# Transformer layer: two gated FFNs, conv and state-space mixer, cross-attention

A Trainium2 kernel in Tile, and a series of changes to it. Each change is traced through the code, then its result is given.

The kernel keeps activations transposed, as eight tiles `h[k]` of 128 features by 512 tokens, and runs a gated FFN, a mixer, a cross-attention and a second FFN that ends in the final norm. `load_w` brings each weight block in by DMA and splits it into float32r parts `hi` and `lo`, and `job` issues three matmuls per contraction block into a PSUM tile of tag `pj`. The RMS factor `r` is formed by `rms` and multiplied in after the projection, since it depends only on the token. In the mixer, the loop over `g` runs `ssd_state`, `ssd_out` and `norm_y` for eight heads at a time and adds the projected group into `yb`. Order between engines comes from the reads and writes of the tiles, and a tile of a tag gets its slot at its first write, once an earlier holder has no reader left.

## The inputs

The reference program's inputs, by name, type and shape:

~~~text
x: float32 [1, 512, 1024]
mem: float32 [1, 256, 1024]
ffn1_norm: float32 [1, 1024]
ffn1_w_gate_up: float32 [1, 1024, 5632]
ffn1_w_down: float32 [1, 2816, 1024]
mix_norm: float32 [1, 1024]
w_in: float32 [1, 1024, 10272]
conv_a_w: float32 [1, 3, 1024]
w_out_a: float32 [1, 1024, 1024]
ssm_conv_w: float32 [1, 4, 3072]
ssm_conv_b: float32 [1, 3072]
ssm_dt_bias: float32 [1, 32]
ssm_a_log: float32 [1, 32]
ssm_d: float32 [1, 32]
ssm_norm: float32 [1, 2048]
w_out_ssm: float32 [1, 2048, 1024]
w_mix_out: float32 [1, 1024, 1024]
xattn_norm: float32 [1, 1024]
mem_norm: float32 [1, 1024]
w_q: float32 [1, 1024, 1024]
w_kv: float32 [1, 1024, 2048]
w_o_x: float32 [1, 1024, 1024]
ffn2_norm: float32 [1, 1024]
ffn2_w_gate_up: float32 [1, 1024, 5632]
ffn2_w_down: float32 [1, 2816, 1024]
final_norm: float32 [1024]
~~~

## The kernel

This version passes the check below.

~~~python
from contextlib import ExitStack
import numpy as np
import concourse.bass as bass
import concourse.tile as tile
from concourse import mybir
from concourse._compat import with_exitstack
F32 = mybir.dt.float32
F32R = mybir.dt.float32r
AF = mybir.ActivationFunctionType
ALU = mybir.AluOpType
AX = mybir.AxisListType
P = 128
T = 512
D = 1024
KD = D // P
FF = 2816
KF = FF // P
M = 256
NH = 32
NG = 4
NC = 4
EPS = 1e-6
COL = {}
_n = 0
for _name, _w in (("ffn1_norm", 8), ("mix_norm", 8), ("xattn_norm", 8), ("mem_norm", 8),
                  ("ffn2_norm", 8), ("final_norm", 8), ("ssm_norm", 16), ("conv_a", 24),
                  ("conv_w", 96), ("conv_b", 24), ("ssm_d", 16)):
    COL[_name] = _n
    _n += _w
NCOL = _n
@with_exitstack
def layer(ctx: ExitStack, tc: tile.TileContext, a, out):
    nc = tc.nc
    V, S, G, TE = nc.vector, nc.scalar, nc.gpsimd, nc.tensor
    cst = ctx.enter_context(tc.tile_pool(name="cst", bufs=1))
    wp = ctx.enter_context(tc.tile_pool(name="wp", bufs=1))
    hs_a = ExitStack()
    hp = hs_a.enter_context(tc.tile_pool(name="hp", bufs=1, side="right"))
    psp = ctx.enter_context(tc.tile_pool(name="psp", bufs=1, space=bass.MemoryType.PSUM))
    dram = ctx.enter_context(tc.tile_pool(name="dram", bufs=1, space=bass.MemoryType.DRAM))
    uid = [0]
    def nm(s):
        uid[0] += 1
        return f"{s}_{uid[0]}"
    def ps(tag="pj"):
        return psp.tile([P, T], F32, tag=tag, name=nm(tag), bufs=5 if tag == "pj" else 3)
    prm = cst.tile([P, NCOL], F32, tag="prm", name="prm")
    nc.sync.dma_start(out=prm, in_=a["prm"])
    h = [hp.tile([P, T], F32, tag=f"h{k}", name=f"h{k}") for k in range(KD)]
    xv = a["xT"].rearrange("(k p) t -> k p t", p=P)
    con = cst.tile([P, 3, P], F32, tag="con", name="con")
    ident, ones, triu = con[:, 0, :], con[:, 1, :], con[:, 2, :]
    eps = cst.tile([P, 1], F32, tag="eps", name="eps")
    V.memset(eps, EPS)
    ahead = []
    def pc(name, i):
        return prm[:, COL[name] + i:COL[name] + i + 1]
    def split(src, hi, lo):
        S.copy(out=hi, in_=src)
        V.tensor_tensor(out=lo, in0=src, in1=hi, op=ALU.subtract)
    def load_w(src, n, parts=1):
        if ahead:
            return ahead.pop(0)
        raw = wp.tile([P, 1024], F32, tag="wr", name=nm("wr"), bufs=3)
        hi = wp.tile([P, 1024], F32R, tag="wh", name=nm("wh"), bufs=3)
        lo = wp.tile([P, 1024], F32R, tag="wl", name=nm("wl"), bufs=3)
        for i in range(parts):
            c = slice(i * n // parts, (i + 1) * n // parts)
            nc.sync.dma_start(out=raw[:, c], in_=src[:, c])
            split(raw[:, c], hi[:, c], lo[:, c])
        return hi, lo
    def job(pt, w, xs, m=P):
        nk = len(xs)
        pieces = -(-nk // 8)
        per = -(-nk // pieces)
        for k0 in range(0, nk, per):
            k1 = min(nk, k0 + per)
            hi, lo = load_w(w[:, k0 * m:k1 * m], (k1 - k0) * m)
            for k in range(k0, k1):
                s_ = slice((k - k0) * m, (k - k0 + 1) * m)
                xh, xl = xs[k]
                TE.matmul(pt, hi[:, s_], xh, start=(k == 0), stop=False)
                TE.matmul(pt, hi[:, s_], xl, start=False, stop=False)
                TE.matmul(pt, lo[:, s_], xh, start=False, stop=(k == nk - 1))
    def gained(src, gname, k, pool, tag="u", bufs=8, n=T):
        hi = pool.tile([P, n], F32R, tag=tag + "h", name=nm("uh"), bufs=bufs)
        lo = pool.tile([P, n], F32R, tag=tag + "l", name=nm("ul"), bufs=bufs)
        g = pc(gname, k)
        S.activation(out=hi, in_=src, func=AF.Copy, scale=g)
        V.scalar_tensor_tensor(out=lo, in0=src, scalar=g, in1=hi, op0=ALU.mult, op1=ALU.subtract)
        return hi, lo
    def rms(tiles, n, pool, width, n_tok=T):
        nt = n_tok // P
        acc = None
        for k, t in enumerate(tiles):
            sq = pool.tile([P, T], F32, tag="sq", name=nm("sq"), bufs=3)[:, :n_tok]
            S.activation(out=sq, in_=t, func=AF.Square)
            if acc is None:
                acc = sq
            else:
                V.tensor_tensor(out=sq, in0=acc, in1=sq, op=ALU.add)
                acc = sq
        p1 = ps("ss")
        for c in range(nt):
            TE.matmul(p1[:, c:c + 1], acc[:, c * P:(c + 1) * P], ones[:, 0:1], start=True, stop=True)
        sd = pool.tile([P, 4], F32, tag="sd", name=nm("sd"), bufs=2)[:, :nt]
        S.activation(out=sd, in_=p1[:, :nt], func=AF.Sqrt, scale=1.0 / n, bias=eps)
        rc = pool.tile([P, 4], F32, tag="rc", name=nm("rc"), bufs=2)[:, :nt]
        V.reciprocal(out=rc, in_=sd)
        dg = pool.tile([P, T], F32, tag="sq", name=nm("dg"), bufs=3)[:, :n_tok]
        V.tensor_tensor(out=dg.rearrange("p (c t) -> p c t", c=nt),
                        in0=ident.unsqueeze(1).to_broadcast([P, nt, P]),
                        in1=rc.unsqueeze(2).to_broadcast([P, nt, P]), op=ALU.mult)
        p2 = ps("ss")
        TE.matmul(p2[:, :n_tok], ones, dg, start=True, stop=True)
        r = pool.tile([P, T], F32, tag="r", name=nm("r"), bufs=2)[:, :n_tok]
        S.copy(out=r, in_=p2[:, :n_tok])
        return r
    nc.sync.dma_start(out=h[0], in_=xv[0])
    first = [load_w(a["w_gu1"][0][:, :8 * P], 8 * P, 2)]
    for k in range(1, 3):
        nc.sync.dma_start(out=h[k], in_=xv[k])
    first.append(load_w(a["w_gu1"][KF][:, :8 * P], 8 * P))
    for k in range(3, KD):
        nc.sync.dma_start(out=h[k], in_=xv[k])
    nc.sync.dma_start(out=con, in_=a["con"].rearrange("p (a b) -> p a b", a=3))
    ahead.extend(first)
    up = ctx.enter_context(tc.tile_pool(name="up", bufs=1))
    wk = ctx.enter_context(tc.tile_pool(name="wk", bufs=1, reuse_waits="tile"))
    def ffn(gname, wgu, wd, fin=None):
        with tc.tile_pool(name=nm("fp"), bufs=1, reuse_waits="tile") as fp:
            u = [gained(h[k], gname, k, up) for k in range(KD)]
            s = []
            for ct in range(KF):
                pg, pu = ps(), ps()
                job(pg, wgu[ct], u)
                job(pu, wgu[KF + ct], u)
                if ct == 0:
                    r = rms(h, D, wk, 2)
                gt = fp.tile([P, T], F32, tag="gt", name=nm("gt"), bufs=2)
                V.tensor_tensor(out=gt, in0=pg, in1=r, op=ALU.mult)
                S.activation(out=gt, in_=gt, func=AF.Silu)
                V.tensor_tensor(out=gt, in0=pu, in1=gt, op=ALU.mult)
                hi = fp.tile([P, T], F32R, tag=f"sh{ct}", name=nm("sh"))
                lo = fp.tile([P, T], F32R, tag=f"sl{ct}", name=nm("sl"))
                split(gt, hi, lo)
                s.append((hi, lo))
            for ct in range(KD):
                if fin is not None and ct == KD - 1:
                    fin(fp, wd[ct], s, r)
                    break
                pd = ps()
                job(pd, wd[ct], s)
                dn = fp.tile([P, T], F32, tag="gt", name=nm("dn"), bufs=2)
                V.scalar_tensor_tensor(out=dn, in0=pd, scalar=0.5, in1=r, op0=ALU.mult,
                                       op1=ALU.mult)
                V.tensor_tensor(out=h[ct], in0=dn, in1=h[ct], op=ALU.add)
                if fin is not None:
                    emit(fp, ct)
    ffn("ffn1_norm", a["w_gu1"], a["w_d1"])
    mo = ctx.enter_context(ExitStack())
    mop = mo.enter_context(tc.tile_pool(name="mo", bufs=1, reuse_waits="tile"))
    yb = [mop.tile([P, T], F32, tag=f"yb{k}", name=f"yb{k}") for k in range(KD)]
    win = a["w_in"]
    u = [gained(h[k], "mix_norm", k, up) for k in range(KD)]
    r = rms(h, D, wk, 2)
    hd = dram.tile([KD, P, T], F32, tag="hd", name="hd")
    for k in range(KD):
        G.dma_start(out=hd[k], in_=h[k])
    hs_a.close()
    def proj(ct):
        p = ps()
        job(p, win[ct], u)
        return p
    def conv(wname, j0, ntap, acc, x):
        S.activation(out=acc, in_=x, func=AF.Copy, scale=pc(wname, j0 + ntap - 1))
        for j in range(ntap - 2, -1, -1):
            d = ntap - 1 - j
            V.scalar_tensor_tensor(out=acc[:, d:], in0=x[:, :T - d], scalar=pc(wname, j0 + j),
                                   in1=acc[:, d:], op0=ALU.mult, op1=ALU.add)
    with tc.tile_pool(name="mx", bufs=1, reuse_waits="tile") as mx:
        def mt(tag, bufs, shape=(P, T), dt=F32):
            return mx.tile(list(shape), dt, tag=tag, name=nm(tag), bufs=bufs)
        pdt = ps()
        job(pdt[0:NH, :], a["w_dt"], u, m=NH)
        dtT = mt("cv", 2)
        V.tensor_tensor(out=dtT[0:NH, :], in0=pdt[0:NH, :], in1=r[0:NH, :], op=ALU.mult)
        ptr = ps("ss")
        for c in range(NC):
            TE.transpose(ptr[:, c * NH:(c + 1) * NH], dtT[0:NH, c * P:(c + 1) * P], ident[0:NH, 0:NH])
        dtb = cst.tile([P, 2, P], F32, tag="dtb", name="dtb")
        nc.sync.dma_start(out=dtb, in_=a["dtb"].rearrange("p (a b) -> p a b", a=2))
        keep = cst.tile([P, 4, P], F32, tag="keep", name="keep")
        dt, acs, dte, eend = (keep[:, i, :] for i in range(4))
        tmp = mt("m", 2, (P, 8, P))
        v, e, t, t2, q, la, dend = (tmp[:, i, :] for i in range(7))
        V.tensor_tensor(out=v.rearrange("p (h c) -> p h c", c=NC),
                        in0=ptr[:, 0:P].rearrange("p (c h) -> p h c", c=NC),
                        in1=dtb[:, 0, :].rearrange("p (h c) -> p h c", c=NC), op=ALU.add)
        S.activation(out=e, in_=v, func=AF.Abs)
        S.activation(out=e, in_=e, func=AF.Exp, scale=-1.0)
        V.tensor_scalar(out=t, in0=e, scalar1=2.0, scalar2=None, op0=ALU.add)
        V.reciprocal(out=t, in_=t)
        V.tensor_tensor(out=t, in0=t, in1=e, op=ALU.mult)
        V.tensor_tensor(out=t2, in0=t, in1=t, op=ALU.mult)
        V.tensor_scalar(out=q, in0=t2, scalar1=2.0 / 17, scalar2=None, op0=ALU.mult)
        for n in range(15, 1, -2):
            V.scalar_tensor_tensor(out=q, in0=q, scalar=2.0 / n, in1=t2, op0=ALU.add, op1=ALU.mult)
        V.scalar_tensor_tensor(out=q, in0=q, scalar=2.0, in1=t, op0=ALU.add, op1=ALU.mult)
        V.scalar_tensor_tensor(out=dt, in0=v, scalar=0.0, in1=q, op0=ALU.max, op1=ALU.add)
        S.activation(out=la, in_=dtb[:, 1, :], func=AF.Exp)
        V.scalar_tensor_tensor(out=la, in0=dt, scalar=-1.0, in1=la, op0=ALU.mult, op1=ALU.mult)
        pa = ps("ss")
        TE.matmul(pa[:, 0:P], triu, la, start=True, stop=True)
        TE.matmul(pa[:, P:2 * P], ones, la, start=True, stop=True)
        S.copy(out=acs, in_=pa[:, 0:P])
        V.tensor_tensor(out=dend, in0=pa[:, P:2 * P], in1=acs, op=ALU.subtract)
        S.activation(out=dend, in_=dend, func=AF.Exp)
        S.activation(out=eend, in_=pa[:, P:2 * P], func=AF.Exp)
        V.tensor_tensor(out=dte, in0=dend, in1=dt, op=ALU.mult)
        pt = ps("ss")
        TE.transpose(pt[:, 0:P], acs, ident)
        S.copy(out=dend, in_=pt[:, 0:P])
        acd = dram.tile([NH * NC, P], F32, tag="acd", name="acd")
        G.dma_start(out=acd, in_=dend)
        hc = lambda x: x.rearrange("p (h c) -> p h c", c=NC)
        acs3, dt3, dte3, eend3 = hc(acs), hc(dt), hc(dte), hc(eend)
        def xbc(ci, tag, bufs):
            p = proj(40 + ci)
            x = mt("cx", 2)
            V.tensor_tensor(out=x, in0=p, in1=r, op=ALU.mult)
            acc = mt("cv", 2)
            conv("conv_w", 4 * ci, 4, acc, x)
            o = mt(tag, bufs)
            S.activation(out=o, in_=acc, func=AF.Silu, bias=pc("conv_b", ci))
            return o
        acd_h = acd.rearrange("(h c) l -> h (c l)", c=NC)
        def ssd_in(g):
            bt = xbc(16 + g, "bt", 2)
            ct = xbc(20 + g, "ct", 2)
            return bt, ct, [xbc(4 * g + i, "xs", 8) for i in range(4)]
        def ssd_state(g, bt, ct, xs):
            hs = slice(8 * g, 8 * g + 8)
            pcb = ps("ss")
            for c in range(NC):
                cs = slice(c * P, (c + 1) * P)
                TE.matmul(pcb[:, cs], bt[:, cs], ct[:, cs], start=True, stop=True)
            cb = mt("cb", 1)
            V.tensor_tensor(out=cb.rearrange("p (c l) -> p c l", c=NC),
                            in0=pcb.rearrange("p (c l) -> p c l", c=NC),
                            in1=triu.unsqueeze(1).to_broadcast([P, NC, P]), op=ALU.mult)
            pbt = ps("ss")
            for c in range(NC - 1):
                cs = slice(c * P, (c + 1) * P)
                TE.transpose(pbt[:, cs], bt[:, cs], ident)
            btok = mt("btok", 1)
            S.copy(out=btok[:, :3 * P], in_=pbt[:, :3 * P])
            xdt, prev = [], []
            for c in range(NC):
                cs = slice(c * P, (c + 1) * P)
                px = ps("ss")
                for i in range(4):
                    TE.transpose(px[:, i * P:(i + 1) * P], xs[i][:, cs], ident)
                px3 = px.rearrange("p (h q) -> p h q", h=8)
                xd = mt("xdt", 4)
                V.tensor_tensor(out=xd.rearrange("p (h q) -> p h q", h=8), in0=px3,
                                in1=dt3[:, hs, c].unsqueeze(2).to_broadcast([P, 8, 64]), op=ALU.mult)
                xdt.append(xd)
                if c < NC - 1:
                    xe = mt("xe", 2)
                    V.tensor_tensor(out=xe.rearrange("p (h q) -> p h q", h=8), in0=px3,
                                    in1=dte3[:, hs, c].unsqueeze(2).to_broadcast([P, 8, 64]),
                                    op=ALU.mult)
                    pst = ps("ss")
                    TE.matmul(pst, btok[:, cs], xe, start=True, stop=True)
                    st = mt("prev", 3)
                    if c == 0:
                        S.copy(out=st, in_=pst)
                    else:
                        V.tensor_tensor(out=st.rearrange("p (h q) -> p h q", h=8),
                                        in0=prev[-1].rearrange("p (h q) -> p h q", h=8),
                                        in1=eend3[:, hs, c].unsqueeze(2).to_broadcast([P, 8, 64]),
                                        op=ALU.mult)
                        V.tensor_tensor(out=st, in0=pst, in1=st, op=ALU.add)
                    prev.append(st)
            return cb, xdt, prev
        def gate_z(g):
            zs = []
            for i in range(4):
                pz = proj(24 + 4 * g + i)
                z = mt("z", 4)
                V.tensor_tensor(out=z, in0=pz, in1=r, op=ALU.mult)
                S.activation(out=z, in_=z, func=AF.Silu)
                zs.append(z)
            return zs
        def ssd_out(g, ct, xs, cb, xdt, prev):
            yg = []
            for i in range(4):
                h0 = 8 * g + 2 * i
                m = mt("m", 2, (P, 2, NC, P))
                G.dma_start(out=m.rearrange("p h c l -> p (h c l)"),
                            in_=acd[h0 * NC:(h0 + 2) * NC, :].rearrange("a l -> (a l)")
                            .partition_broadcast(P))
                ea = mt("ea", 2)
                for hh in range(2):
                    G.dma_start(out=ea[64 * hh:64 * hh + 64, :],
                                in_=acd_h[h0 + hh].partition_broadcast(64))
                S.activation(out=ea, in_=ea, func=AF.Exp)
                for hh in range(2):
                    for c in range(NC):
                        sc = acs[:, (h0 + hh) * NC + c:(h0 + hh) * NC + c + 1]
                        V.tensor_scalar(out=m[:, hh, c, :], in0=m[:, hh, c, :], scalar1=sc,
                                        scalar2=sc, op0=ALU.min, op1=ALU.subtract)
                S.activation(out=m, in_=m, func=AF.Exp)
                for hh in range(2):
                    V.tensor_tensor(out=m[:, hh], in0=m[:, hh],
                                    in1=cb.rearrange("p (c l) -> p c l", c=NC), op=ALU.mult)
                yd = ps("ss")
                for c in range(NC):
                    cs = slice(c * P, (c + 1) * P)
                    for hh in range(2):
                        q0 = (2 * i + hh) * 64
                        TE.matmul(yd[64 * hh:64 * hh + 64, cs], xdt[c][:, q0:q0 + 64], m[:, hh, c, :],
                                  start=True, stop=True)
                yo = ps("ss")
                for c in range(1, NC):
                    cs = slice(c * P, (c + 1) * P)
                    TE.matmul(yo[:, cs], prev[c - 1][:, i * P:(i + 1) * P], ct[:, cs],
                              start=True, stop=True)
                V.tensor_tensor(out=ea[:, P:], in0=yo[:, P:], in1=ea[:, P:], op=ALU.mult)
                y = mt("yg", 4)
                V.scalar_tensor_tensor(out=y, in0=xs[i], scalar=pc("ssm_d", 4 * g + i), in1=yd,
                                       op0=ALU.mult, op1=ALU.add)
                V.tensor_tensor(out=y[:, P:], in0=y[:, P:], in1=ea[:, P:], op=ALU.add)
                yg.append(y)
            return yg
        def norm_y(g, yg, zs):
            for i in range(4):
                V.tensor_tensor(out=yg[i], in0=yg[i], in1=zs[i], op=ALU.mult)
            rg = rms(yg, 512, wk, 2)
            yn = []
            for i in range(4):
                V.scalar_tensor_tensor(out=yg[i], in0=yg[i], scalar=pc("ssm_norm", 4 * g + i),
                                       in1=rg, op0=ALU.mult, op1=ALU.mult)
                hi, lo = mt("ynh", 4, dt=F32R), mt("ynl", 4, dt=F32R)
                split(yg[i], hi, lo)
                yn.append((hi, lo))
            return yn
        nxt = ssd_in(0)
        for g in range(NG):
            bt, ct, xs = nxt
            cb, xdt, prev = ssd_state(g, bt, ct, xs)
            zs = gate_z(g)
            yn = norm_y(g, ssd_out(g, ct, xs, cb, xdt, prev), zs)
            if g < NG - 1:
                nxt = ssd_in(g + 1)
            else:
                sgb = []
                for k in range(KD):
                    p = proj(72 + k)
                    t = mt("xs", 8)
                    V.tensor_tensor(out=t, in0=p, in1=r, op=ALU.mult)
                    S.activation(out=t, in_=t, func=AF.Sigmoid)
                    sgb.append(t)
            for k in range(KD):
                p = ps()
                job(p, a["w_os"][k][:, g * 512:(g + 1) * 512], yn)
                if g == 0:
                    S.copy(out=yb[k], in_=p)
                else:
                    V.tensor_tensor(out=yb[k], in0=p, in1=yb[k], op=ALU.add)
                if g == NG - 1:
                    V.tensor_tensor(out=yb[k], in0=yb[k], in1=sgb[k], op=ALU.mult)
    with tc.tile_pool(name="mb", bufs=1, reuse_waits="tile") as mb:
        def wt(tag, bufs, dt=F32):
            return mb.tile([P, T], dt, tag=tag, name=nm(tag), bufs=bufs)
        hp = ctx.enter_context(tc.tile_pool(name="hp2", bufs=1, side="right", reuse_waits="tile"))
        h = [hp.tile([P, T], F32, tag=f"h{k}", name=f"hb{k}") for k in range(KD)]
        for k in range(KD):
            G.dma_start(out=h[k], in_=hd[k])
        xs_m = ExitStack()
        xm = xs_m.enter_context(tc.tile_pool(name="xm", bufs=1, side="right", reuse_waits="tile"))
        mem = xm.tile([P, KD, M], F32, tag="mem", name="mem")
        G.dma_start(out=mem, in_=a["memT"].rearrange("(k p) t -> p k t", p=P))
        r2 = wt("r2", 1)
        S.activation(out=r2, in_=r, func=AF.Square)
        ya = []
        for k in range(KD):
            pcg, pv, pb = proj(8 + k), proj(16 + k), proj(k)
            c = wt("c", 2)
            V.tensor_tensor(out=c, in0=pcg, in1=r2, op=ALU.mult)
            v = wt("v", 2)
            V.tensor_tensor(out=v, in0=pv, in1=c, op=ALU.mult)
            acc = wt("c", 2)
            conv("conv_a", 3 * k, 3, acc, v)
            b = wt("b", 2)
            V.tensor_tensor(out=b, in0=pb, in1=r, op=ALU.mult)
            V.tensor_tensor(out=b, in0=b, in1=acc, op=ALU.mult)
            hi, lo = wt("yah", 8, F32R), wt("yal", 8, F32R)
            split(b, hi, lo)
            ya.append((hi, lo))
        mg = []
        for k in range(KD):
            pga = proj(64 + k)
            ga = wt("c", 2)
            V.tensor_tensor(out=ga, in0=pga, in1=r, op=ALU.mult)
            S.activation(out=ga, in_=ga, func=AF.Sigmoid)
            pya = ps()
            job(pya, a["w_oa"][k], ya)
            V.tensor_tensor(out=ga, in0=pya, in1=ga, op=ALU.mult)
            V.tensor_tensor(out=ga, in0=ga, in1=yb[k], op=ALU.add)
            hi, lo = wt("mgh", 8, F32R), wt("mgl", 8, F32R)
            split(ga, hi, lo)
            mg.append((hi, lo))
        mt_ = [mem[:, k, :] for k in range(KD)]
        rm = rms(mt_, D, wk, 3, M)
        for k in range(KD):
            V.scalar_tensor_tensor(out=mt_[k], in0=mt_[k], scalar=pc("mem_norm", k), in1=rm,
                                   op0=ALU.mult, op1=ALU.mult)
        for k in range(KD):
            p = ps()
            job(p, a["w_mo"][k], mg)
            V.tensor_tensor(out=h[k], in0=p, in1=h[k], op=ALU.add)
    mo.close()
    with tc.tile_pool(name="xa", bufs=1, reuse_waits="tile") as xa:
        kT, vm = [], []
        with tc.tile_pool(name="xn", bufs=1, reuse_waits="tile") as xm:
            mn = []
            for k in range(KD):
                hi = xm.tile([P, M], F32R, tag="mnh", name=nm("mnh"), bufs=8)
                lo = xm.tile([P, M], F32R, tag="mnl", name=nm("mnl"), bufs=8)
                split(mt_[k], hi, lo)
                mn.append((hi, lo))
            for k in range(KD):
                p = ps()
                job(p[:, :M], a["w_k"][k], mn)
                kh = xa.tile([P, M], F32R, tag=f"kh{k}", name=f"kh{k}")
                kl = xa.tile([P, M], F32R, tag=f"kl{k}", name=f"kl{k}")
                S.copy(out=kh, in_=p[:, :M])
                V.tensor_tensor(out=kl, in0=p[:, :M], in1=kh, op=ALU.subtract)
                kT.append((kh, kl))
            for n in range(2):
                pv = [ps(), ps()]
                for k0 in range(0, KD, 2):
                    wh, wl = load_w(a["w_v"][n][:, k0 * T:(k0 + 2) * T], 2 * T)
                    for k in (k0, k0 + 1):
                        s_ = slice((k - k0) * T, (k - k0 + 1) * T)
                        for i in range(2):
                            ms = slice(i * P, (i + 1) * P)
                            mh, ml = mn[k][0][:, ms], mn[k][1][:, ms]
                            TE.matmul(pv[i], mh, wh[:, s_], start=(k == 0), stop=False)
                            TE.matmul(pv[i], mh, wl[:, s_], start=False, stop=False)
                            TE.matmul(pv[i], ml, wh[:, s_], start=False, stop=(k == KD - 1))
                for i in range(2):
                    vh = xa.tile([P, T], F32R, tag=f"vh{n}{i}", name=f"vh{n}{i}")
                    vl = xa.tile([P, T], F32R, tag=f"vl{n}{i}", name=f"vl{n}{i}")
                    S.copy(out=vh, in_=pv[i])
                    V.tensor_tensor(out=vl, in0=pv[i], in1=vh, op=ALU.subtract)
                    vm.append((vh, vl))
        xs_m.close()
        u = [gained(h[k], "xattn_norm", k, up) for k in range(KD)]
        with tc.tile_pool(name="xo", bufs=1, reuse_waits="tile") as xo:
            def xt(tag, bufs, shape=(P, T), dt=F32):
                return xo.tile(list(shape), dt, tag=tag, name=nm(tag), bufs=bufs)
            o = []
            rr = []
            def query(hd):
                qs = []
                for j in range(2):
                    p = ps()
                    job(p, a["w_q"][2 * hd + j], u)
                    if not rr:
                        rr.append(rms(h, D, wk, 3))
                    r = rr[0]
                    qf = xt("qf", 2)
                    V.tensor_tensor(out=qf, in0=p, in1=r, op=ALU.mult)
                    hi, lo = xt("qh", 6, dt=F32R), xt("ql", 6, dt=F32R)
                    split(qf, hi, lo)
                    qs.append((hi, lo))
                return qs
            def attend(hd, qs):
                pp = [ps("ss") for _ in range(2)]
                pth = []
                probs = []
                for c2 in range(2):
                    sc = pp[c2]
                    for cc in range(2):
                        cs = slice((2 * c2 + cc) * P, (2 * c2 + cc + 1) * P)
                        o_ = sc[:, cc * M:(cc + 1) * M]
                        for j in range(2):
                            (qh, ql), (kh, kl) = qs[j], kT[2 * hd + j]
                            TE.matmul(o_, qh[:, cs], kh, start=(j == 0), stop=False)
                            TE.matmul(o_, qh[:, cs], kl, start=False, stop=False)
                            TE.matmul(o_, ql[:, cs], kh, start=False, stop=(j == 1))
                    mx_ = xt("mxs", 4, (P, 8))
                    V.tensor_reduce(out=mx_[:, 0:2], in_=sc.rearrange("p (c m) -> p c m", c=2),
                                    op=ALU.max, axis=AX.X)
                    V.tensor_scalar(out=mx_[:, 2:4], in0=mx_[:, 0:2], scalar1=-1.0 / 16, scalar2=None,
                                    op0=ALU.mult)
                    e = xt("e", 2)
                    for cc in range(2):
                        es = slice(cc * M, (cc + 1) * M)
                        S.activation(out=e[:, es], in_=sc[:, es], func=AF.Exp, scale=1.0 / 16,
                                     bias=mx_[:, 2 + cc:3 + cc], accum_out=mx_[:, 4 + cc:5 + cc])
                    V.reciprocal(out=mx_[:, 6:8], in_=mx_[:, 4:6])
                    for cc in range(2):
                        es = slice(cc * M, (cc + 1) * M)
                        V.tensor_scalar(out=e[:, es], in0=e[:, es], scalar1=mx_[:, 6 + cc:7 + cc],
                                        scalar2=None, op0=ALU.mult)
                    probs.append(e)
                for mk in range(2):
                    tp = ps("ss")
                    for c in range(NC):
                        TE.transpose(tp[:, c * P:(c + 1) * P],
                                     probs[c // 2][:, (c % 2) * M + mk * P:(c % 2) * M + (mk + 1) * P],
                                     ident)
                    hi, lo = xt("ph", 2, dt=F32R), xt("pl", 2, dt=F32R)
                    S.copy(out=hi, in_=tp)
                    V.tensor_tensor(out=lo, in0=tp, in1=hi, op=ALU.subtract)
                    pth.append((hi, lo))
                for j in range(2):
                    po = ps()
                    n, off = hd // 2, (hd % 2) * M + j * P
                    for mk in range(2):
                        vh, vl = vm[2 * n + mk]
                        ph, pl = pth[mk]
                        TE.matmul(po, vh[:, off:off + P], ph, start=(mk == 0), stop=False)
                        TE.matmul(po, vh[:, off:off + P], pl, start=False, stop=False)
                        TE.matmul(po, vl[:, off:off + P], ph, start=False, stop=(mk == 1))
                    hi, lo = xt("oh", 8, dt=F32R), xt("ol", 8, dt=F32R)
                    S.copy(out=hi, in_=po)
                    V.tensor_tensor(out=lo, in0=po, in1=hi, op=ALU.subtract)
                    o.append((hi, lo))
            q = [query(0), query(1)]
            for hd in range(4):
                if hd < 2:
                    q.append(query(hd + 2))
                attend(hd, q[hd])
            for k in range(KD):
                p = ps()
                job(p, a["w_o"][k], o)
                V.tensor_tensor(out=h[k], in0=p, in1=h[k], op=ALU.add)
    ot = [None]
    acc = [None]
    def emit(pool, k):
        if ot[0] is None:
            ot[0] = pool.tile([P, NC, D], F32, tag="ot", name="ot")
        sq = wk.tile([P, T], F32, tag="sq", name=nm("sq"), bufs=3)
        S.activation(out=sq, in_=h[k], func=AF.Square)
        if acc[0] is not None:
            V.tensor_tensor(out=sq, in0=acc[0], in1=sq, op=ALU.add)
        acc[0] = sq
        V.tensor_scalar(out=h[k], in0=h[k], scalar1=pc("final_norm", k), scalar2=None, op0=ALU.mult)
        pt = ps("ss")
        for c in range(NC):
            TE.transpose(pt[:, c * P:(c + 1) * P], h[k][:, c * P:(c + 1) * P], ident)
        S.copy(out=ot[0][:, :, k * P:(k + 1) * P], in_=pt.rearrange("p (c f) -> p c f", c=NC))
    def finish(pool, w, s, r):
        k7 = KD - 1
        per = 8
        ws = [load_w(w[:, k0 * P:min(KF, k0 + per) * P], (min(KF, k0 + per) - k0) * P)
              for k0 in range(0, KF, per)]
        ov = out.rearrange("(c p) f -> c p f", p=P)
        sd = wk.tile([P, 8], F32, tag="sdf", name="sdf", bufs=1)
        for half in range(2):
            hs = slice(half * 256, half * 256 + 256)
            pd = ps()
            for k in range(KF):
                hi, lo = ws[k // per]
                c = slice((k % per) * P, (k % per + 1) * P)
                TE.matmul(pd[:, :256], hi[:, c], s[k][0][:, hs], start=(k == 0), stop=False)
                TE.matmul(pd[:, :256], hi[:, c], s[k][1][:, hs], start=False, stop=False)
                TE.matmul(pd[:, :256], lo[:, c], s[k][0][:, hs], start=False, stop=(k == KF - 1))
            dn = pool.tile([P, T], F32, tag="gt", name=nm("dn"), bufs=2)
            V.scalar_tensor_tensor(out=dn[:, :256], in0=pd[:, :256], scalar=0.5, in1=r[:, hs],
                                   op0=ALU.mult, op1=ALU.mult)
            V.tensor_tensor(out=h[k7][:, hs], in0=dn[:, :256], in1=h[k7][:, hs], op=ALU.add)
            sq = wk.tile([P, T], F32, tag="sq", name=nm("sq"), bufs=3)
            S.activation(out=sq[:, :256], in_=h[k7][:, hs], func=AF.Square)
            V.tensor_scalar(out=h[k7][:, hs], in0=h[k7][:, hs], scalar1=pc("final_norm", k7),
                            scalar2=None, op0=ALU.mult)
            p1 = ps()
            for j in range(2):
                c = 2 * half + j
                TE.matmul(p1[:, j:j + 1], acc[0][:, c * P:(c + 1) * P], ones[:, 0:1],
                          start=True, stop=False)
                TE.matmul(p1[:, j:j + 1], sq[:, j * P:(j + 1) * P], ones[:, 0:1],
                          start=False, stop=True)
            o2 = slice(2 * half, 2 * half + 2)
            S.activation(out=sd[:, o2], in_=p1[:, 0:2], func=AF.Sqrt, scale=1.0 / D, bias=eps)
            rc = sd[:, 4 + 2 * half:6 + 2 * half]
            V.reciprocal(out=rc, in_=sd[:, o2])
            pt = ps("ss")
            for j in range(2):
                c = 2 * half + j
                TE.transpose(pt[:, j * P:(j + 1) * P], h[k7][:, c * P:(c + 1) * P], ident)
            for j in range(2):
                c = 2 * half + j
                V.tensor_scalar(out=ot[0][:, c, :k7 * P], in0=ot[0][:, c, :k7 * P],
                                scalar1=rc[:, j:j + 1], scalar2=None, op0=ALU.mult)
                S.activation(out=ot[0][:, c, k7 * P:], in_=pt[:, j * P:(j + 1) * P], func=AF.Copy,
                             scale=rc[:, j:j + 1])
                (nc.sync if j == 0 else S).dma_start(out=ov[c], in_=ot[0][:, c, :])
    ffn("ffn2_norm", a["w_gu2"], a["w_d2"], finish)
def _chunks(w, m=P):
    k, n = w.shape
    return np.ascontiguousarray(
        w.reshape(k // P, P, n // m, m).transpose(2, 1, 0, 3)).reshape(n // m, P, k // P * m)
def _rows(v):
    return v.reshape(-1, P).T
def _taps(w):
    k, n = w.shape
    return w.reshape(k, n // P, P).transpose(2, 1, 0).reshape(P, -1)
def kernel(**inputs):
    import concourse.bacc as bacc
    from concourse.bass_utils import run_bass_kernel_spmd
    x = {n: np.asarray(v) for n, v in inputs.items()}
    w_in = x["w_in"][0]
    i_dt = 8192
    arrays = {
        "xT": np.ascontiguousarray(x["x"][0].T),
        "memT": np.ascontiguousarray(x["mem"][0].T),
        "prm": np.ascontiguousarray(np.concatenate(
            [_rows(x[n].reshape(-1)) for n in ("ffn1_norm", "mix_norm", "xattn_norm", "mem_norm",
                                               "ffn2_norm", "final_norm", "ssm_norm")]
            + [_taps(x["conv_a_w"][0]), _taps(x["ssm_conv_w"][0]), _rows(x["ssm_conv_b"][0]),
               _rows(np.repeat(x["ssm_d"][0], 64))], axis=1)),
        "con": np.concatenate([np.eye(P), np.ones((P, P)), np.triu(np.ones((P, P)))],
                              axis=1).astype(np.float32),
        "dtb": np.ascontiguousarray(np.broadcast_to(np.concatenate(
            [np.repeat(x["ssm_dt_bias"][0], NC), np.repeat(x["ssm_a_log"][0], NC)]), (P, 2 * P))),
        "w_gu1": _chunks(x["ffn1_w_gate_up"][0]),
        "w_d1": _chunks(x["ffn1_w_down"][0]),
        "w_in": _chunks(np.concatenate([w_in[:, :i_dt], w_in[:, i_dt + NH:]], axis=1)),
        "w_dt": _chunks(w_in[:, i_dt:i_dt + NH], NH)[0],
        "w_oa": _chunks(x["w_out_a"][0]),
        "w_os": _chunks(x["w_out_ssm"][0]),
        "w_mo": _chunks(x["w_mix_out"][0]),
        "w_q": _chunks(x["w_q"][0]),
        "w_k": _chunks(x["w_kv"][0][:, :D]),
        "w_v": _chunks(x["w_kv"][0][:, D:], T),
        "w_o": _chunks(x["w_o_x"][0]),
        "w_gu2": _chunks(x["ffn2_w_gate_up"][0]),
        "w_d2": _chunks(x["ffn2_w_down"][0]),
    }
    nc = bacc.Bacc("TRN2", target_bir_lowering=False, num_devices=1)
    args = {n: nc.dram_tensor("in_" + n, v.shape, mybir.dt.from_np(v.dtype),
                              kind="ExternalInput").ap() for n, v in arrays.items()}
    out = nc.dram_tensor("out_y", (T, D), F32, kind="ExternalOutput").ap()
    with tile.TileContext(nc) as tc:
        layer(tc, args, out)
    res = run_bass_kernel_spmd(nc, [{"in_" + n: v for n, v in arrays.items()}], core_ids=[0])
    return np.asarray(res.results[0]["out_y"])[None]
~~~

## The check

Each version is built for the chip and then run in the instruction-level simulator with its race detector on. The run must end, and the outputs must be finite and agree with the reference within bounds. A version can fail by a data race (a PSUM bank conflict among them), a semaphore race, a deadlock, NaN or inf, wrong values, a read of memory that it has not written, or a refusal by the build. The simulator fills memory that was never written with NaN and refuses most reads of bytes that still belong to an earlier tile. Tile gives a tile its slot at its first write; tiles of one tag take their slots in the order in which the code first writes them, while other ready work may be reordered; a deadlock over slots is found when the kernel is built.

## Change 1, to the kernel above

~~~diff
--- before.py
+++ after.py
@@ -347,13 +347,14 @@
                 yn.append((hi, lo))
             return yn
         nxt = ssd_in(0)
+        zs = gate_z(0)
         for g in range(NG):
             bt, ct, xs = nxt
             cb, xdt, prev = ssd_state(g, bt, ct, xs)
-            zs = gate_z(g)
             yn = norm_y(g, ssd_out(g, ct, xs, cb, xdt, prev), zs)
             if g < NG - 1:
                 nxt = ssd_in(g + 1)
+                zs = gate_z(g + 1)
             else:
                 sgb = []
                 for k in range(KD):
@@ -478,9 +479,8 @@
                     split(qf, hi, lo)
                     qs.append((hi, lo))
                 return qs
-            def attend(hd, qs):
+            def scores(hd, qs):
                 pp = [ps("ss") for _ in range(2)]
-                pth = []
                 probs = []
                 for c2 in range(2):
                     sc = pp[c2]
@@ -508,6 +508,9 @@
                         V.tensor_scalar(out=e[:, es], in0=e[:, es], scalar1=mx_[:, 6 + cc:7 + cc],
                                         scalar2=None, op0=ALU.mult)
                     probs.append(e)
+                return probs
+            def values(hd, probs):
+                pth = []
                 for mk in range(2):
                     tp = ps("ss")
                     for c in range(NC):
@@ -532,10 +535,13 @@
                     V.tensor_tensor(out=lo, in0=po, in1=hi, op=ALU.subtract)
                     o.append((hi, lo))
             q = [query(0), query(1)]
+            pr = scores(0, q[0])
             for hd in range(4):
                 if hd < 2:
                     q.append(query(hd + 2))
-                attend(hd, q[hd])
+                values(hd, pr)
+                if hd < 3:
+                    pr = scores(hd + 1, q[hd + 1])
             for k in range(KD):
                 p = ps()
                 job(p, a["w_o"][k], o)
~~~

The change computes `gate_z` one group ahead of its use and splits `attend` into `scores` and `values`, with `scores` for the next head issued after `values` of the current one. Two things are to be checked: whether each `zs` read by `norm_y` belongs to the group in hand within the four `z` slots, and whether the two `e` slots hold a head's `probs` until `values` has transposed them.

`gate_z(0)` runs before the loop, and `zs = gate_z(g + 1)` follows `norm_y` under `if g < NG - 1`, for g = 0, 1, 2. Each call projects blocks 24 + 4g + i of its own argument and writes four tiles of `mt("z", 4)`. The last readers of the old four are the multiplies by `zs[i]` in `norm_y`, which stand earlier in the code and need nothing from the new tiles. So the four slots pass from group to group, and `norm_y(g, ...)` always holds the gate of group g.

`scores` writes two `e` tiles, one per `c2`, which fills `xt("e", 2)`. `values(hd, pr)` transposes both before `scores(hd + 1, q[hd + 1])` first writes the next pair, and those transposes do not depend on the new pair. The probabilities therefore stay in place until they are used.

`q` has three entries at hd = 0 and four from hd = 1, so index hd + 1 exists. The seventh and eighth `qh` tiles need only the slots of `q[0]`, already read by `scores(0, q[0])`.

Verdict: it passes the check.

Result: the version passed the check.

## Change 2, to the kernel above

~~~diff
--- before.py
+++ after.py
@@ -347,10 +347,10 @@
                 yn.append((hi, lo))
             return yn
         nxt = ssd_in(0)
+        zs = gate_z(0)
         for g in range(NG):
             bt, ct, xs = nxt
             cb, xdt, prev = ssd_state(g, bt, ct, xs)
-            zs = gate_z(g)
             yn = norm_y(g, ssd_out(g, ct, xs, cb, xdt, prev), zs)
             if g < NG - 1:
                 nxt = ssd_in(g + 1)
~~~

The change replaces the `gate_z(g)` call inside the loop over `g` with one `gate_z(0)` call before the loop. Two things are to be checked: whether the four `z` slots stay held until the last `norm_y` that reads them, and whether the `zs` that `norm_y` multiplies into `yg` is the gate of group `g` in every iteration.

The single call `zs = gate_z(0)` writes four tiles of `mt("z", 4)`, and no other line left in the loop asks for tag `z`. `norm_y` reads them in `V.tensor_tensor(out=yg[i], in0=yg[i], in1=zs[i], op=ALU.mult)`, a line that writes only `yg[i]`. The four slots thus stay held and unchanged through g = 3, and no fifth request waits for one.

Inside `gate_z`, the projection is `proj(24 + 4 * g + i)`. With argument 0 it covers blocks 24 to 27 of `win`. `ssd_out(g, ...)` returns the outputs of heads 8g to 8g + 7, whose gates are blocks 28 to 31, 32 to 35 and 36 to 39 for g = 1, 2, 3. The loop never rebinds `zs`.

Twelve of the sixteen feature blocks are therefore multiplied by the gate of group 0. `norm_y` normalises that product, `job(p, a["w_os"][k][:, g * 512:(g + 1) * 512], yn)` projects it into `p`, which is added into `yb[k]`, and it travels through `mg` and `h` to the output. Every tile read is written and finite, so what comes out is wrong numbers.

Verdict: it gives wrong values.

Result: the version gave wrong values.

~~~text
output 0 (1, 512, 1024): relative error 9.083e-01 (under 2e-2 is asked for); farthest at (0, 235, 30): -53.09510040283203 for 52.47882843017578
~~~

## Change 3, to the kernel above

~~~diff
--- before.py
+++ after.py
@@ -151,12 +151,12 @@
                     break
                 pd = ps()
                 job(pd, wd[ct], s)
+                if fin is not None and ct > 0:
+                    emit(fp, ct - 1)
                 dn = fp.tile([P, T], F32, tag="gt", name=nm("dn"), bufs=2)
                 V.scalar_tensor_tensor(out=dn, in0=pd, scalar=0.5, in1=r, op0=ALU.mult,
                                        op1=ALU.mult)
                 V.tensor_tensor(out=h[ct], in0=dn, in1=h[ct], op=ALU.add)
-                if fin is not None:
-                    emit(fp, ct)
     ffn("ffn1_norm", a["w_gu1"], a["w_d1"])
     mo = ctx.enter_context(ExitStack())
     mop = mo.enter_context(tc.tile_pool(name="mo", bufs=1, reuse_waits="tile"))
~~~

The change makes the down-projection loop of `ffn` call `emit(fp, ct - 1)` after the job of block `ct`, in place of `emit(fp, ct)` at the end of the block. Two things are to be checked: whether `emit` has written every column block of `ot` below `k7 * P` before `finish` scales it, and whether `h[ct - 1]` holds its residual sum when `emit` reads it.

In the second FFN `fin` is `finish`, and the loop leaves at `if fin is not None and ct == KD - 1` with `break`, before the line that holds `emit(fp, ct - 1)`. That line runs for ct = 1 to 6, so `emit` gets k = 0 to 5. Each call writes `ot[0][:, :, k * P:(k + 1) * P]`, and together they fill columns 0 to 767.

`finish` then runs `V.tensor_scalar` with `in0=ot[0][:, c, :k7 * P]`, and k7 * P is 896. Columns 768 to 895 belong to k = 6, and no line has written them. The scaling in half 0 with c = 0 already reads them, and the simulator refuses that read.

For k = 0 to 5 the residual sum into `h[ct - 1]` stands one iteration before the `emit` that reads it, so that place holds. The missing call also leaves the square of `h[6]` out of `acc[0]`. The `p1` matmuls read that sum earlier, but it is written and finite, so they raise nothing and the read of `ot` is met first.

Verdict: it reads memory that it has not written, or goes out of bounds.

Result: the version read memory that it had not written, or went out of bounds.

~~~text
RuntimeError: Attempt to read data for sbuf tensor ot_10995 (id: 1581) accessed memory that's potentially conflicting with
  - ol_1547_8864 (line 464, id: 1299)
~~~

## Change 4, on top of change 1

~~~diff
--- before.py
+++ after.py
@@ -18,6 +18,8 @@
 M = 256
 NH = 32
 NG = 4
+MB = 5
+PJ = 5
 NC = 4
 EPS = 1e-6
 COL = {}
@@ -32,6 +34,7 @@
 def layer(ctx: ExitStack, tc: tile.TileContext, a, out):
     nc = tc.nc
     V, S, G, TE = nc.vector, nc.scalar, nc.gpsimd, nc.tensor
+    DQ = nc.sync
     cst = ctx.enter_context(tc.tile_pool(name="cst", bufs=1))
     wp = ctx.enter_context(tc.tile_pool(name="wp", bufs=1))
     hs_a = ExitStack()
@@ -43,7 +46,7 @@
         uid[0] += 1
         return f"{s}_{uid[0]}"
     def ps(tag="pj"):
-        return psp.tile([P, T], F32, tag=tag, name=nm(tag), bufs=5 if tag == "pj" else 3)
+        return psp.tile([P, T], F32, tag=tag, name=nm(tag), bufs=PJ if tag == "pj" else 8 - PJ)
     prm = cst.tile([P, NCOL], F32, tag="prm", name="prm")
     nc.sync.dma_start(out=prm, in_=a["prm"])
     h = [hp.tile([P, T], F32, tag=f"h{k}", name=f"h{k}") for k in range(KD)]
@@ -107,12 +110,9 @@
         S.activation(out=sd, in_=p1[:, :nt], func=AF.Sqrt, scale=1.0 / n, bias=eps)
         rc = pool.tile([P, 4], F32, tag="rc", name=nm("rc"), bufs=2)[:, :nt]
         V.reciprocal(out=rc, in_=sd)
-        dg = pool.tile([P, T], F32, tag="sq", name=nm("dg"), bufs=3)[:, :n_tok]
-        V.tensor_tensor(out=dg.rearrange("p (c t) -> p c t", c=nt),
-                        in0=ident.unsqueeze(1).to_broadcast([P, nt, P]),
-                        in1=rc.unsqueeze(2).to_broadcast([P, nt, P]), op=ALU.mult)
         p2 = ps("ss")
-        TE.matmul(p2[:, :n_tok], ones, dg, start=True, stop=True)
+        for c in range(nt):
+            TE.transpose(p2[:, c * P:(c + 1) * P], rc[:, c:c + 1].to_broadcast([P, P]), ident)
         r = pool.tile([P, T], F32, tag="r", name=nm("r"), bufs=2)[:, :n_tok]
         S.copy(out=r, in_=p2[:, :n_tok])
         return r
@@ -151,12 +151,12 @@
                     break
                 pd = ps()
                 job(pd, wd[ct], s)
+                if fin is not None and ct > 0:
+                    emit(fp, ct - 1)
                 dn = fp.tile([P, T], F32, tag="gt", name=nm("dn"), bufs=2)
                 V.scalar_tensor_tensor(out=dn, in0=pd, scalar=0.5, in1=r, op0=ALU.mult,
                                        op1=ALU.mult)
                 V.tensor_tensor(out=h[ct], in0=dn, in1=h[ct], op=ALU.add)
-                if fin is not None:
-                    emit(fp, ct)
     ffn("ffn1_norm", a["w_gu1"], a["w_d1"])
     mo = ctx.enter_context(ExitStack())
     mop = mo.enter_context(tc.tile_pool(name="mo", bufs=1, reuse_waits="tile"))
@@ -176,7 +176,7 @@
         S.activation(out=acc, in_=x, func=AF.Copy, scale=pc(wname, j0 + ntap - 1))
         for j in range(ntap - 2, -1, -1):
             d = ntap - 1 - j
-            V.scalar_tensor_tensor(out=acc[:, d:], in0=x[:, :T - d], scalar=pc(wname, j0 + j),
+            G.scalar_tensor_tensor(out=acc[:, d:], in0=x[:, :T - d], scalar=pc(wname, j0 + j),
                                    in1=acc[:, d:], op0=ALU.mult, op1=ALU.add)
     with tc.tile_pool(name="mx", bufs=1, reuse_waits="tile") as mx:
         def mt(tag, bufs, shape=(P, T), dt=F32):
@@ -192,8 +192,8 @@
         nc.sync.dma_start(out=dtb, in_=a["dtb"].rearrange("p (a b) -> p a b", a=2))
         keep = cst.tile([P, 4, P], F32, tag="keep", name="keep")
         dt, acs, dte, eend = (keep[:, i, :] for i in range(4))
-        tmp = mt("m", 2, (P, 8, P))
-        v, e, t, t2, q, la, dend = (tmp[:, i, :] for i in range(7))
+        tmp = [mt("m", MB, (P, 4, P)) for _ in range(2)]
+        v, e, t, t2, q, la, dend = (tmp[i // 4][:, i % 4, :] for i in range(7))
         V.tensor_tensor(out=v.rearrange("p (h c) -> p h c", c=NC),
                         in0=ptr[:, 0:P].rearrange("p (c h) -> p h c", c=NC),
                         in1=dtb[:, 0, :].rearrange("p (h c) -> p h c", c=NC), op=ALU.add)
@@ -297,30 +297,29 @@
             yg = []
             for i in range(4):
                 h0 = 8 * g + 2 * i
-                m = mt("m", 2, (P, 2, NC, P))
-                G.dma_start(out=m.rearrange("p h c l -> p (h c l)"),
-                            in_=acd[h0 * NC:(h0 + 2) * NC, :].rearrange("a l -> (a l)")
-                            .partition_broadcast(P))
+                ms = []
+                for hh in range(2):
+                    m = mt("m", MB)
+                    DQ.dma_start(out=m, in_=acd_h[h0 + hh].partition_broadcast(P))
+                    m4 = m.rearrange("p (c l) -> p c l", c=NC)
+                    G.tensor_tensor(out=m4, in0=m4,
+                                    in1=acs[:, (h0 + hh) * NC:(h0 + hh + 1) * NC].unsqueeze(2)
+                                    .to_broadcast([P, NC, P]), op=ALU.subtract)
+                    S.activation(out=m, in_=m, func=AF.Relu, scale=-1.0)
+                    S.activation(out=m, in_=m, func=AF.Exp, scale=-1.0)
+                    V.tensor_tensor(out=m, in0=m, in1=cb, op=ALU.mult)
+                    ms.append(m)
                 ea = mt("ea", 2)
                 for hh in range(2):
-                    G.dma_start(out=ea[64 * hh:64 * hh + 64, :],
-                                in_=acd_h[h0 + hh].partition_broadcast(64))
+                    DQ.dma_start(out=ea[64 * hh:64 * hh + 64, :],
+                                 in_=acd_h[h0 + hh].partition_broadcast(64))
                 S.activation(out=ea, in_=ea, func=AF.Exp)
-                for hh in range(2):
-                    for c in range(NC):
-                        sc = acs[:, (h0 + hh) * NC + c:(h0 + hh) * NC + c + 1]
-                        V.tensor_scalar(out=m[:, hh, c, :], in0=m[:, hh, c, :], scalar1=sc,
-                                        scalar2=sc, op0=ALU.min, op1=ALU.subtract)
-                S.activation(out=m, in_=m, func=AF.Exp)
-                for hh in range(2):
-                    V.tensor_tensor(out=m[:, hh], in0=m[:, hh],
-                                    in1=cb.rearrange("p (c l) -> p c l", c=NC), op=ALU.mult)
                 yd = ps("ss")
                 for c in range(NC):
                     cs = slice(c * P, (c + 1) * P)
                     for hh in range(2):
                         q0 = (2 * i + hh) * 64
-                        TE.matmul(yd[64 * hh:64 * hh + 64, cs], xdt[c][:, q0:q0 + 64], m[:, hh, c, :],
+                        TE.matmul(yd[64 * hh:64 * hh + 64, cs], xdt[c][:, q0:q0 + 64], ms[hh][:, cs],
                                   start=True, stop=True)
                 yo = ps("ss")
                 for c in range(1, NC):
@@ -522,7 +521,7 @@
                     V.tensor_tensor(out=lo, in0=tp, in1=hi, op=ALU.subtract)
                     pth.append((hi, lo))
                 for j in range(2):
-                    po = ps()
+                    po = ps("ss")
                     n, off = hd // 2, (hd % 2) * M + j * P
                     for mk in range(2):
                         vh, vl = vm[2 * n + mk]
~~~

The change moves the `conv` taps to `G`, rebuilds the `m` tiles per head, forms `r` by transposes, moves `po` to tag `ss`, and calls `emit` one block later. Two things are to be checked: whether `G.scalar_tensor_tensor` is an instruction the build accepts on that engine, and whether `acc` and `ot` cover all of `h[0]` to `h[KD - 2]` when `finish` reads them.

In `conv` the tap line is now `G.scalar_tensor_tensor(...)`, and `G` is `nc.gpsimd`. The instruction takes a tensor, the per-partition scalar `pc(wname, j0 + j)` and a second tensor. The Trainium skill's page "VectorE: DVE Perf Modes" treats `scalar_tensor_tensor` among the Vector engine's instructions, and the build accepts it on that engine alone; every other use in the code is on `V`. The first such line met is in `nxt = ssd_in(0)`, through `xbc(16 + g, "bt", 2)` and `conv("conv_w", 4 * ci, 4, acc, x)`. The build stops there.

In the second FFN `emit(fp, ct - 1)` runs for ct = 1 to 6, because the loop breaks at ct = 7 ahead of it. Blocks 0 to 5 reach `acc` and `ot`, and nothing adds block 6. `finish` reads `ot[0][:, c, :k7 * P]`, 896 columns, of which 768 to 895 are unwritten, and `acc[0]` lacks one square.

That second fault needs a running program. The engine is rejected while the program is still being built, so it is met first.

Verdict: the build refuses it.

Result: the version was refused by the build.

~~~text
ValueError: I-2624: Engine Pool is invalid for TensorScalarPtr instruction. Must be DVE. A scalar_tensor_tensor runs only on the Vector engine (DVE), and the compiler refuses the program. Use nc.vector.scalar_tensor_tensor
  line 348, in layer: nxt = ssd_in(0)
  line 239, in ssd_in: bt = xbc(16 + g, "bt", 2)
  line 233, in xbc: conv("conv_w", 4 * ci, 4, acc, x)
  line 179, in conv: G.scalar_tensor_tensor(out=acc[:, d:], in0=x[:, :T - d], scalar=pc(wname, j0 + j),
~~~

## Change 5, on top of change 1

This one passes the check and is taken as given; later changes start from it.

~~~diff
--- before.py
+++ after.py
@@ -18,6 +18,8 @@
 M = 256
 NH = 32
 NG = 4
+MB = 5
+PJ = 5
 NC = 4
 EPS = 1e-6
 COL = {}
@@ -32,6 +34,7 @@
 def layer(ctx: ExitStack, tc: tile.TileContext, a, out):
     nc = tc.nc
     V, S, G, TE = nc.vector, nc.scalar, nc.gpsimd, nc.tensor
+    DQ = nc.sync
     cst = ctx.enter_context(tc.tile_pool(name="cst", bufs=1))
     wp = ctx.enter_context(tc.tile_pool(name="wp", bufs=1))
     hs_a = ExitStack()
@@ -43,7 +46,7 @@
         uid[0] += 1
         return f"{s}_{uid[0]}"
     def ps(tag="pj"):
-        return psp.tile([P, T], F32, tag=tag, name=nm(tag), bufs=5 if tag == "pj" else 3)
+        return psp.tile([P, T], F32, tag=tag, name=nm(tag), bufs=PJ if tag == "pj" else 8 - PJ)
     prm = cst.tile([P, NCOL], F32, tag="prm", name="prm")
     nc.sync.dma_start(out=prm, in_=a["prm"])
     h = [hp.tile([P, T], F32, tag=f"h{k}", name=f"h{k}") for k in range(KD)]
@@ -107,12 +110,9 @@
         S.activation(out=sd, in_=p1[:, :nt], func=AF.Sqrt, scale=1.0 / n, bias=eps)
         rc = pool.tile([P, 4], F32, tag="rc", name=nm("rc"), bufs=2)[:, :nt]
         V.reciprocal(out=rc, in_=sd)
-        dg = pool.tile([P, T], F32, tag="sq", name=nm("dg"), bufs=3)[:, :n_tok]
-        V.tensor_tensor(out=dg.rearrange("p (c t) -> p c t", c=nt),
-                        in0=ident.unsqueeze(1).to_broadcast([P, nt, P]),
-                        in1=rc.unsqueeze(2).to_broadcast([P, nt, P]), op=ALU.mult)
         p2 = ps("ss")
-        TE.matmul(p2[:, :n_tok], ones, dg, start=True, stop=True)
+        for c in range(nt):
+            TE.transpose(p2[:, c * P:(c + 1) * P], rc[:, c:c + 1].to_broadcast([P, P]), ident)
         r = pool.tile([P, T], F32, tag="r", name=nm("r"), bufs=2)[:, :n_tok]
         S.copy(out=r, in_=p2[:, :n_tok])
         return r
@@ -151,12 +151,12 @@
                     break
                 pd = ps()
                 job(pd, wd[ct], s)
+                if fin is not None and ct > 0:
+                    emit(fp, ct - 1)
                 dn = fp.tile([P, T], F32, tag="gt", name=nm("dn"), bufs=2)
                 V.scalar_tensor_tensor(out=dn, in0=pd, scalar=0.5, in1=r, op0=ALU.mult,
                                        op1=ALU.mult)
                 V.tensor_tensor(out=h[ct], in0=dn, in1=h[ct], op=ALU.add)
-                if fin is not None:
-                    emit(fp, ct)
     ffn("ffn1_norm", a["w_gu1"], a["w_d1"])
     mo = ctx.enter_context(ExitStack())
     mop = mo.enter_context(tc.tile_pool(name="mo", bufs=1, reuse_waits="tile"))
@@ -192,8 +192,8 @@
         nc.sync.dma_start(out=dtb, in_=a["dtb"].rearrange("p (a b) -> p a b", a=2))
         keep = cst.tile([P, 4, P], F32, tag="keep", name="keep")
         dt, acs, dte, eend = (keep[:, i, :] for i in range(4))
-        tmp = mt("m", 2, (P, 8, P))
-        v, e, t, t2, q, la, dend = (tmp[:, i, :] for i in range(7))
+        tmp = [mt("m", MB, (P, 4, P)) for _ in range(2)]
+        v, e, t, t2, q, la, dend = (tmp[i // 4][:, i % 4, :] for i in range(7))
         V.tensor_tensor(out=v.rearrange("p (h c) -> p h c", c=NC),
                         in0=ptr[:, 0:P].rearrange("p (c h) -> p h c", c=NC),
                         in1=dtb[:, 0, :].rearrange("p (h c) -> p h c", c=NC), op=ALU.add)
@@ -297,30 +297,29 @@
             yg = []
             for i in range(4):
                 h0 = 8 * g + 2 * i
-                m = mt("m", 2, (P, 2, NC, P))
-                G.dma_start(out=m.rearrange("p h c l -> p (h c l)"),
-                            in_=acd[h0 * NC:(h0 + 2) * NC, :].rearrange("a l -> (a l)")
-                            .partition_broadcast(P))
+                ms = []
+                for hh in range(2):
+                    m = mt("m", MB)
+                    DQ.dma_start(out=m, in_=acd_h[h0 + hh].partition_broadcast(P))
+                    m4 = m.rearrange("p (c l) -> p c l", c=NC)
+                    G.tensor_tensor(out=m4, in0=m4,
+                                    in1=acs[:, (h0 + hh) * NC:(h0 + hh + 1) * NC].unsqueeze(2)
+                                    .to_broadcast([P, NC, P]), op=ALU.subtract)
+                    S.activation(out=m, in_=m, func=AF.Relu, scale=-1.0)
+                    S.activation(out=m, in_=m, func=AF.Exp, scale=-1.0)
+                    V.tensor_tensor(out=m, in0=m, in1=cb, op=ALU.mult)
+                    ms.append(m)
                 ea = mt("ea", 2)
                 for hh in range(2):
-                    G.dma_start(out=ea[64 * hh:64 * hh + 64, :],
-                                in_=acd_h[h0 + hh].partition_broadcast(64))
+                    DQ.dma_start(out=ea[64 * hh:64 * hh + 64, :],
+                                 in_=acd_h[h0 + hh].partition_broadcast(64))
                 S.activation(out=ea, in_=ea, func=AF.Exp)
-                for hh in range(2):
-                    for c in range(NC):
-                        sc = acs[:, (h0 + hh) * NC + c:(h0 + hh) * NC + c + 1]
-                        V.tensor_scalar(out=m[:, hh, c, :], in0=m[:, hh, c, :], scalar1=sc,
-                                        scalar2=sc, op0=ALU.min, op1=ALU.subtract)
-                S.activation(out=m, in_=m, func=AF.Exp)
-                for hh in range(2):
-                    V.tensor_tensor(out=m[:, hh], in0=m[:, hh],
-                                    in1=cb.rearrange("p (c l) -> p c l", c=NC), op=ALU.mult)
                 yd = ps("ss")
                 for c in range(NC):
                     cs = slice(c * P, (c + 1) * P)
                     for hh in range(2):
                         q0 = (2 * i + hh) * 64
-                        TE.matmul(yd[64 * hh:64 * hh + 64, cs], xdt[c][:, q0:q0 + 64], m[:, hh, c, :],
+                        TE.matmul(yd[64 * hh:64 * hh + 64, cs], xdt[c][:, q0:q0 + 64], ms[hh][:, cs],
                                   start=True, stop=True)
                 yo = ps("ss")
                 for c in range(1, NC):
@@ -522,7 +521,7 @@
                     V.tensor_tensor(out=lo, in0=tp, in1=hi, op=ALU.subtract)
                     pth.append((hi, lo))
                 for j in range(2):
-                    po = ps()
+                    po = ps("ss")
                     n, off = hd // 2, (hd % 2) * M + j * P
                     for mk in range(2):
                         vh, vl = vm[2 * n + mk]
@@ -577,6 +576,8 @@
                 TE.matmul(pd[:, :256], hi[:, c], s[k][0][:, hs], start=(k == 0), stop=False)
                 TE.matmul(pd[:, :256], hi[:, c], s[k][1][:, hs], start=False, stop=False)
                 TE.matmul(pd[:, :256], lo[:, c], s[k][0][:, hs], start=False, stop=(k == KF - 1))
+            if half == 0:
+                emit(pool, KD - 2)
             dn = pool.tile([P, T], F32, tag="gt", name=nm("dn"), bufs=2)
             V.scalar_tensor_tensor(out=dn[:, :256], in0=pd[:, :256], scalar=0.5, in1=r[:, hs],
                                    op0=ALU.mult, op1=ALU.mult)
~~~

## Change 6, on top of change 5

~~~diff
--- before.py
+++ after.py
@@ -570,14 +570,14 @@
         for half in range(2):
             hs = slice(half * 256, half * 256 + 256)
             pd = ps()
+            if half == 1:
+                emit(pool, KD - 2)
             for k in range(KF):
                 hi, lo = ws[k // per]
                 c = slice((k % per) * P, (k % per + 1) * P)
                 TE.matmul(pd[:, :256], hi[:, c], s[k][0][:, hs], start=(k == 0), stop=False)
                 TE.matmul(pd[:, :256], hi[:, c], s[k][1][:, hs], start=False, stop=False)
                 TE.matmul(pd[:, :256], lo[:, c], s[k][0][:, hs], start=False, stop=(k == KF - 1))
-            if half == 0:
-                emit(pool, KD - 2)
             dn = pool.tile([P, T], F32, tag="gt", name=nm("dn"), bufs=2)
             V.scalar_tensor_tensor(out=dn[:, :256], in0=pd[:, :256], scalar=0.5, in1=r[:, hs],
                                    op0=ALU.mult, op1=ALU.mult)
~~~

The change moves `emit(pool, KD - 2)` in `finish` from after the matmuls of half 0 to before the matmuls of half 1. Two things are to be checked: whether `acc[0]` includes the square of `h[KD - 2]` when each half's `p1` matmuls read it, and whether the columns of `ot[0]` for block `KD - 2` are written before each half scales and stores them.

When `finish` starts, the loop of `ffn` has run `emit` for k = 0 to 5 only. Half 0 skips the call, since `if half == 1` is false, and goes on to its `p1` matmuls. They read `acc[0]` with the squares of `h[0]` to `h[5]`; the square of `h[6]` joins the sum only in half 1. That is a fault of value for tokens 0 to 255, but the tile is written and finite, so the matmuls run.

Still in half 0, `V.tensor_scalar` takes `in0=ot[0][:, c, :k7 * P]` for c = 0 and 1. The slice spans columns 0 to 895. Six calls of `emit` have filled columns 0 to 767, and columns 768 to 895 are written by `emit(pool, KD - 2)`, which stands in the next iteration.

That later write overlaps the scaled slice, so it is ordered after this read and cannot be drawn ahead of it. The first scaling of half 0 therefore reads 128 columns of `ot` that nothing has written, and the simulator refuses it.

Verdict: it reads memory that it has not written, or goes out of bounds.

Result: the version read memory that it had not written, or went out of bounds.

~~~text
RuntimeError: Attempt to read data for sbuf tensor ot_10987 (id: 1589) accessed memory that's potentially conflicting with
  - ol_1556_8855 (line 464, id: 1308)
~~~

## Change 7, on top of change 5

~~~diff
--- before.py
+++ after.py
@@ -46,7 +46,7 @@
         uid[0] += 1
         return f"{s}_{uid[0]}"
     def ps(tag="pj"):
-        return psp.tile([P, T], F32, tag=tag, name=nm(tag), bufs=PJ if tag == "pj" else 8 - PJ)
+        return psp.tile([P, T], F32, tag=tag, name=nm(tag), bufs=5 if tag == "pj" else 3)
     prm = cst.tile([P, NCOL], F32, tag="prm", name="prm")
     nc.sync.dma_start(out=prm, in_=a["prm"])
     h = [hp.tile([P, T], F32, tag=f"h{k}", name=f"h{k}") for k in range(KD)]
@@ -110,9 +110,12 @@
         S.activation(out=sd, in_=p1[:, :nt], func=AF.Sqrt, scale=1.0 / n, bias=eps)
         rc = pool.tile([P, 4], F32, tag="rc", name=nm("rc"), bufs=2)[:, :nt]
         V.reciprocal(out=rc, in_=sd)
+        dg = pool.tile([P, T], F32, tag="sq", name=nm("dg"), bufs=3)[:, :n_tok]
+        V.tensor_tensor(out=dg.rearrange("p (c t) -> p c t", c=nt),
+                        in0=ident.unsqueeze(1).to_broadcast([P, nt, P]),
+                        in1=rc.unsqueeze(2).to_broadcast([P, nt, P]), op=ALU.mult)
         p2 = ps("ss")
-        for c in range(nt):
-            TE.transpose(p2[:, c * P:(c + 1) * P], rc[:, c:c + 1].to_broadcast([P, P]), ident)
+        TE.matmul(p2[:, :n_tok], ones, dg, start=True, stop=True)
         r = pool.tile([P, T], F32, tag="r", name=nm("r"), bufs=2)[:, :n_tok]
         S.copy(out=r, in_=p2[:, :n_tok])
         return r
~~~

The change writes the `ps` slot counts as 5 and 3 and makes `rms` form `r` with a matmul of `ones` and the diagonal tile `dg`. Two things are to be checked: whether `dg` can take one of the three `sq` slots while earlier `sq` tiles still have readers, and whether the product in `p2` holds each token's `rc` value on every partition.

The `sq` chain in `rms` writes each new tile, adds `acc` into it and makes it the new `acc`, so the older tile loses its last reader with that addition. After the last tile of the chain only `acc` is still needed, by the `p1` matmuls, and it holds one of three slots. `dg` is the next tile of the tag. It waits for additions that are already behind it in the code and take no input from `dg`. After the matmul into `p2` its slot is free again, so no circle forms. `PJ` is 5, so the written counts 5 and 3 equal the earlier ones and fill eight banks.

`rc[t, c]` is the factor of token c * 128 + t. The multiply by `ident` puts `rc[p, c]` at column t of chunk c only where p = t, and zero elsewhere. A matmul computes `lhsT.T @ rhs`, so with `ones` each row of `p2` is the column sum of `dg`: 127 zeros and `rc[t, c]`. All partitions receive it, for 512 or 256 tokens alike.

Verdict: it passes the check.

Result: the version passed the check.

## Change 8, on top of change 5

~~~diff
--- before.py
+++ after.py
@@ -110,9 +110,12 @@
         S.activation(out=sd, in_=p1[:, :nt], func=AF.Sqrt, scale=1.0 / n, bias=eps)
         rc = pool.tile([P, 4], F32, tag="rc", name=nm("rc"), bufs=2)[:, :nt]
         V.reciprocal(out=rc, in_=sd)
+        rb = pool.tile([P, T], F32, tag="sq", name=nm("rb"), bufs=3)[:, :n_tok]
+        V.tensor_copy(out=rb.rearrange("p (c t) -> p c t", c=nt),
+                      in_=rc.unsqueeze(2).to_broadcast([P, nt, P]))
         p2 = ps("ss")
         for c in range(nt):
-            TE.transpose(p2[:, c * P:(c + 1) * P], rc[:, c:c + 1].to_broadcast([P, P]), ident)
+            TE.transpose(p2[:, c * P:(c + 1) * P], rb[:, c * P:(c + 1) * P], ident)
         r = pool.tile([P, T], F32, tag="r", name=nm("r"), bufs=2)[:, :n_tok]
         S.copy(out=r, in_=p2[:, :n_tok])
         return r
~~~

The change copies `rc` broadcast along the free dimension into a new tile `rb` of tag `sq`, and `rms` transposes slices of `rb` in place of broadcast views of `rc`. Two things are to be checked: whether each transposed slice of `rb` leaves a token's `rc` value on all partitions of `p2`, and whether `rb` obtains one of the three `sq` slots without a circular wait.

`rc` holds on partition t, column c, the factor of token c * 128 + t. `V.tensor_copy` reads `rc.unsqueeze(2).to_broadcast([P, nt, P])` and writes every column of `rb`, so `rb[t, c * P + j]` is `rc[t, c]` for j = 0 to 127. `TE.transpose` of the slice of chunk c swaps row and column: row j, column t of the output is `rc[t, c]`. The value does not depend on j, so each of the 128 partitions of `p2` gets the factor of each token. With nt = 4 the slices fill 512 columns, and with nt = 2 they fill the 256 that `S.copy` reads.

The tag `sq` has three slots. When `rb` is first written, the additions have released every earlier tile of the chain except the last, `acc`, whose readers are the `p1` matmuls. `rb` depends on those matmuls through `rc`, and they depend on nothing in `rb`. A slot is therefore available, and the transposes release it before a later `rms` or `emit` needs all three. No wait closes on itself.

Verdict: it passes the check.

Result: the version passed the check.

## Change 9, on top of change 5

~~~diff
--- before.py
+++ after.py
@@ -110,9 +110,12 @@
         S.activation(out=sd, in_=p1[:, :nt], func=AF.Sqrt, scale=1.0 / n, bias=eps)
         rc = pool.tile([P, 4], F32, tag="rc", name=nm("rc"), bufs=2)[:, :nt]
         V.reciprocal(out=rc, in_=sd)
+        rb = pool.tile([P, T], F32, tag="sq", name=nm("rb"), bufs=3)[:, :n_tok]
+        V.tensor_copy(out=rb.rearrange("p (c t) -> p c t", c=nt),
+                      in_=rc.unsqueeze(2).to_broadcast([P, nt, P]))
         p2 = ps("ss")
         for c in range(nt):
-            TE.transpose(p2[:, c * P:(c + 1) * P], rc[:, c:c + 1].to_broadcast([P, P]), ident)
+            TE.transpose(p2[:, c * P:(c + 1) * P], rb[:, c * P:(c + 1) * P], ident)
         r = pool.tile([P, T], F32, tag="r", name=nm("r"), bufs=2)[:, :n_tok]
         S.copy(out=r, in_=p2[:, :n_tok])
         return r
@@ -350,10 +353,10 @@
         for g in range(NG):
             bt, ct, xs = nxt
             cb, xdt, prev = ssd_state(g, bt, ct, xs)
+            zs = gate_z(g)
             yn = norm_y(g, ssd_out(g, ct, xs, cb, xdt, prev), zs)
             if g < NG - 1:
                 nxt = ssd_in(g + 1)
-                zs = gate_z(g + 1)
             else:
                 sgb = []
                 for k in range(KD):
~~~

The change makes `rms` transpose a tile `rb` filled from `rc`, and moves the in-loop gate call to `gate_z(g)` after `ssd_state`, with `gate_z(0)` still before the loop. Two things are to be checked: whether the four `z` slots written before the loop are released for the `gate_z(g)` tiles, and whether `rb` obtains an `sq` slot that no live tile holds.

`gate_z(0)` before the loop writes four tiles of `mt("z", 4)`, and the last access to each is `S.activation(out=z, in_=z, func=AF.Silu)`. At g = 0 the line `zs = gate_z(g)` rebinds the name before `norm_y` runs, so nothing else ever reads the first four. Their slots come free after the four activations, which stand earlier and do not depend on the new tiles. From g = 1 on, the slots come free after the multiplies by `zs[i]` in the previous `norm_y`. Each `norm_y(g, ...)` receives blocks 24 + 4g to 27 + 4g, the gate of its group; the early call is only repeated work.

In `rms`, the addition for each new `sq` tile is the last reader of the older one, so `acc` alone is live after the last addition, and at least two of three slots can serve. `rb` waits on the `p1` matmuls through `rc`, never the reverse. Its slice for chunk c has `rc[t, c]` along all of row t, so the transpose leaves that value in column t on every partition of `p2`.

Verdict: it passes the check.

Result: the version passed the check.
